# A change to a kernel

A Trainium2 kernel in Tile. Each change is traced through the code before it is run; then its result is given, and at the end why.

## The inputs

From the reference program:

~~~python
D_MODEL = 2048
BATCH = 1
SEQ = 256
DEPTH = 2
N_EVEN = (DEPTH + 1) // 2
N_ODD = DEPTH // 2
SSD_WIDTH = D_MODEL
SSD_HEAD_DIM = 64
SSD_HEADS = SSD_WIDTH // SSD_HEAD_DIM
SSD_GROUPS = 4
SSD_STATE = 128
SSD_CONV = 4
SSD_CHUNK = 256
SSD_CONV_DIM = SSD_WIDTH + 2 * SSD_GROUPS * SSD_STATE
ATT_HEADS = 16
ATT_HEAD_DIM = 128
ATT_WIDTH = ATT_HEADS * ATT_HEAD_DIM
MOBA_BLOCK = 256
MOBA_TOPK = 3
MOBA_Q_CHUNK = 64
ROPE_THETA = 500000.0
ROPE_DIM = ATT_HEAD_DIM // 4
_Z_END = SSD_WIDTH
_XBC_END = _Z_END + SSD_CONV_DIM
_DT_END = _XBC_END + SSD_HEADS
_Q_END = _DT_END + ATT_WIDTH
_K_END = _Q_END + ATT_WIDTH
_V_END = _K_END + ATT_WIDTH
IN0_WIDTH = _V_END + ATT_WIDTH
SPLITS0 = (_Z_END, _XBC_END, _DT_END, _Q_END, _K_END, _V_END)
MIX0_WIDTH = SSD_WIDTH + ATT_WIDTH
S5_WIDTH = D_MODEL
S5_GROUP = 16
S5_GROUPS = S5_WIDTH // S5_GROUP
S5_STATE = 64
S5_SCAN_CHUNK = 128
S5_C_STD = 0.5
DEEPNORM_ALPHA = (2 * DEPTH) ** 0.25
DEEPNORM_BETA = (8 * DEPTH) ** -0.25
~~~

The reference program's inputs, by name, type and shape:

~~~text
x: float32 [1, 256, 2048]
in0_w: float32 [1, 2048, 13344]
conv_w: float32 [1, 4, 3072]
conv_b: float32 [1, 3072]
dt_bias: float32 [1, 32]
a_log: float32 [1, 32]
ssd_d: float32 [1, 32]
ssd_norm_g: float32 [1, 2048]
out0_w: float32 [1, 4096, 2048]
in1_w: float32 [1, 2048, 4096]
s5_lam_re: float32 [1, 128, 64]
s5_lam_im: float32 [1, 128, 64]
s5_log_dt: float32 [1, 128]
s5_b_re: float32 [1, 128, 64, 16]
s5_b_im: float32 [1, 128, 64, 16]
s5_c_re: float32 [1, 128, 16, 64]
s5_c_im: float32 [1, 128, 16, 64]
s5_d: float32 [1, 2048]
glu_w: float32 [1, 2048, 4096]
out1_w: float32 [1, 2048, 2048]
ln_g: float32 [2, 2048]
ln_b: float32 [2, 2048]
~~~

## The kernel

This version passes the check below. Parts that the changes do not touch are left out, as marked.

~~~python
import math
from collections import deque
from contextlib import ExitStack
import numpy as np
import concourse.bass as bass
from concourse import mybir
F32 = mybir.dt.float32
F32R = mybir.dt.float32r
AF = mybir.ActivationFunctionType
OP = mybir.AluOpType
PSUM = bass.MemoryType.PSUM
DRAM = bass.MemoryType.DRAM
P = 128
S = 256
D = 2048
KT = D // P
UK = 2
CU = KT // UK
# ... lines 19 to 25 stand in the diff
NEG = -1e30
SCALE = 128.0 ** -0.5
MAGIC = 12582912.0
PI_C1 = 6.28125
PI_C2 = float(np.float16(2 * math.pi - PI_C1))
PI_C3 = 2 * math.pi - PI_C1 - PI_C2
PI_LIM = 3.1415925
SLOT = np.array([[8 * (q // 4) + 4 * (q % 2) + 2 * ((q // 2 % 2) ^ h) + q // 2 % 2 for q in range(64)] for h in range(2)])
DUP = np.concatenate([SLOT[:, 4 * b : 4 * b + 4].reshape(-1) for b in range(16)])
GORDER = [16 * h + p + 8 * i for h in range(8) for p in range(8) for i in range(2)]
CONST = {}
PARAM = {}
def _fields(table, spec):
    at = 0
    for name, n in spec:
        table[name] = (at, at + n)
        at += n
    return at
NCONST = _fields(CONST, [("ident", 128), ("causal", 256), ("tril", 128), ("smask", 4),
# ... lines 45 to 74 left out
def _blocks(w0, w1, order):
    w0, w1 = (w.reshape(KT // 2, 2, P, 512)[order] for w in (w0, w1))
    pairs = [[w0[:, 0], w1[:, 1]], [w0[:, 1], w1[:, 0]]]
    return np.stack([np.concatenate(p, 2) for p in pairs], 1).reshape(-1, P, UK * 512)
def _layout(inp):
# ... lines 80 to 83 left out
    a["xt"] = np.ascontiguousarray(x.T.reshape(KT, P, S).transpose(1, 0, 2))
    a["xn"] = np.ascontiguousarray(x.reshape(2, P, 4, 512).transpose(2, 1, 0, 3))
    w = f["in0_w"][0]
    z, xs, b, c, dt = w[:, :2048], w[:, 2048:4096], w[:, 4096:4608], w[:, 4608:5120], w[:, 5120:5152]
    q, k, v, g = (w[:, 5152 + 2048 * i : 7200 + 2048 * i] for i in range(4))
    perm = np.concatenate([np.r_[0:16, 32:48, 16:32, 48:128] + 128 * h for h in range(16)])
    q, k = q[:, perm], k[:, perm]
    a["wdt"] = np.ascontiguousarray(dt.reshape(KT, P, 32).transpose(1, 0, 2))
    cols = [_chunk(b)] + [_chunk4(m) for m in (c, xs, z)]
    for h in range(4):
        cols += [(_chunk if i == 2 else _chunk4)(m[:, 512 * h : 512 * h + 512]) for i, m in enumerate((q, k, v, g))]
    a["wi0"] = np.concatenate(cols, 0)
    w = f["out0_w"][0].reshape(32, P, D)
    order = list(range(16, 28)) + list(range(16)) + list(range(28, 32))
    tail = list(range(16, 32)) + list(range(16))
    a["wo0"] = np.concatenate([_chunk(w[tail if c == 3 else order, :, 512 * c : 512 * c + 512].reshape(4096, 512)) for c in range(4)], 0)
    w = f["in1_w"][0]
    a["wi1"] = np.concatenate([_chunk(w[:, :512]), _chunk4(w[:, 512:2048]), _chunk(w[:, 2048:])], 0)
    gw = f["glu_w"][0]
# ... lines 103 to 109 stand in the diff
    pr = np.zeros((P, NPARAM), np.float32)
    def put(name, m):
        lo, hi = PARAM[name]
        pr[: m.shape[0], lo:hi] = m.reshape(m.shape[0], -1)
    ft = list(range(16, 24)) + list(range(16))
    put("convw", f["conv_w"][0].T.reshape(24, P, 4)[ft].transpose(1, 0, 2))
    put("convb", f["conv_b"][0].reshape(24, P)[ft].T)
    put("normg", f["ssd_norm_g"][0].reshape(16, P).T)
    put("ln0g", f["ln_g"][0].reshape(16, P).T)
    put("ln0b", f["ln_b"][0].reshape(16, P).T)
    put("ssdd", np.broadcast_to(f["ssd_d"][0], (P, 32)))
    put("dtb", f["dt_bias"][0][:, None])
    put("alog", f["a_log"][0][:, None])
    def two(m):
        m = np.broadcast_to(m, (128, 64))[GORDER]
        dup = np.concatenate([m[DUP].T, m[DUP].T], 0)
        nat = m.reshape(64, 2, 64).transpose(1, 0, 2).reshape(P, 64)
        pair = m[SLOT].transpose(0, 2, 1).reshape(P, 64)
        return np.concatenate([dup, nat, pair], 1)
# ... lines 129 to 141 left out
def trunk(tc, io, out):
    nc = tc.nc
    V, A, G, T = nc.vector, nc.scalar, nc.gpsimd, nc.tensor
# ... lines 145 to 148 left out
    with ExitStack() as top:
        enter = top.enter_context
        cst = enter(tc.tile_pool(name="cst", bufs=1))
        slot = enter(tc.tile_pool(name="slot", bufs=1))
        st = enter(tc.tile_pool(name="st", bufs=4))
        main = enter(tc.tile_pool(name="main", bufs=1, space=PSUM))
        dram = enter(tc.tile_pool(name="dram", bufs=1, space=DRAM))
        ct = cst.tile([P, NCONST], F32, name="consts")
        pt = cst.tile([P, NPARAM], F32, name="params")
        def C(name):
            lo, hi = CONST[name]
            return ct[:, lo:hi]
        def PR(name):
            lo, hi = PARAM[name]
            return pt[:, lo:hi]
        ident = C("ident")
        def aux():
            return auxp.tile([P, 512], F32, tag="aux", name=nm("aux"))
        def big(tag, shape, dt=F32):
            return slot.tile(shape, dt, tag=tag, name=nm(tag))
        units = []
        for name in ("wi0", "wo0", "wi1", "wglu", "wo1"):
            units += [io[name][i] for i in range(io[name].shape[0])]
        ready = {}
        special = {}
        nsplit = [0]
        early = {}
# ... lines 176 to 181 stand in the diff
            pin = ExitStack()
            if engine in line:
                pin.enter_context(tc.issue_after(line[engine].ins))
            return pin
        def chained(engine, f, *args, **kw):
            with inline(engine):
                ins = f(*args, **kw)
            line[engine] = ins
            return ins
        def split_high(n, raw, wh):
            with inline(A):
                ins = A.activation(wh, raw, AF.Copy)
            if A in line:
                line[A] = ins
            return ins
        def split(n, raw, wh, wl, high=None):
            high = high or split_high(n, raw, wh)
            with inline(V):
                low = V.tensor_tensor(wl, raw, wh.bitcast(F32), op=OP.subtract)
# ... lines 201 to 213 left out
                raw = st.tile([P, UK, 512], F32, tag="raw", name=nm("raw"))
# ... lines 215 to 241 left out
        def run(job):
            with ExitStack() as pin:
                for ins in splits.get(min(unit[0] + 2, nsplit[0] - 1), ()):
                    pin.enter_context(tc.issue_after(ins.ins))
                job()
        def pump(left):
            n = -(-len(jobs) // max(left, 1))
            for _ in range(n):
                run(jobs.popleft())
            if back:
                goal[1] += len(back) / max(goal[0] - unit[0], 1)
            while back and goal[1] >= 1.0:
                run(back.popleft())
                goal[1] -= 1.0
        def drain():
            while jobs:
                run(jobs.popleft())
        def finish():
            while back:
                run(back.popleft())
            goal[1] = 0.0
        def banks():
            turnno[0] += 1
            return [main.tile([P, 512], F32, tag=f"m{turnno[0] % 2}{o}", name=nm("main")) for o in range(2)]
        def xmm(ps, o, wpair, j, hk, start, stop, cs=slice(0, 2 * S), acc=None):
            (xh, xl), k = hk
# ... lines 268 to 275 stand in the diff
            if 0 in terms:
                T.matmul(ps[o].rearrange("p (a n) -> p a n", a=2), wh[:, j, sl], x2[:, :, k, :], start=start, stop=False,
                         skip_group_check=True)
            if 1 in terms:
                T.matmul(ps[o][:, 0:S], wl[:, j, sl], x2[:, 0, k, :], start=False, stop=stop, skip_group_check=True)
        def quads(t):
            return t.rearrange("p k (j n) -> p (k j) n", n=S)
        def product_pairs(hl, wide=None):
            ps = wide or banks()
            nu = CU if wide else CU // 2
            for u in range(nu):
                split_to(unit[0] + 3)
                wpair = ready.pop(unit[0])
                if not wide:
                    wpair = [quads(t) for t in wpair]
                nj, last = 2 if wide else 4, u == nu - 1
                steps = [(j, o) for j in range(nj) for o in range(len(ps))]
                if last:
                    steps = [(j, o) for o in range(len(ps)) for j in range(nj)]
                with inline(T):
                    for part in ([steps[:nj], steps[nj:]] if last else [steps]):
                        for terms, (j, o) in [(t, s) for t in ((0,), (1,)) for s in part]:
                            pairmm(ps, wpair, j, o, hl(u * nj + j), u == 0 and j == 0, last and j == nj - 1, terms)
# ... lines 299 to 304 left out
        def wmm(ps, u, nu, hl, wpair, late=None):
# ... lines 306 to 310 left out
            for terms in ((0, 2), (1,)) if late else ((0, 1, 2),):
                if late and terms == (1,):
                    late()
                for j, o in steps:
                    first, end = u == 0 and j == 0, u == nu - 1 and j == UK - 1
                    (xh, xl), k = hl(u * UK + j)
                    sl = slice(o * P, o * P + P)
                    for i in terms:
                        l, r = ((wh, xh), (wh, xl), (wl, xh))[i]
                        T.matmul(pv[o // 2][:, o % 2, :], l[:, j, sl], r[:, k, :],
                                 start=first and i == 0 and o % 2 == 0, stop=end and i == 2 and o % 2 == 1,
                                 skip_group_check=True)
        def product(kind, hl, nu=CU, prelude=None, late=None):
            ps = banks()
            for u in range(nu):
# ... lines 326 to 331 left out
                else:
                    last = u == nu - 1
                    steps = [(j, o) for o in range(2) for j in range(UK)] if last else [(j, o) for j in range(UK) for o in range(2)]
                    for j, o in steps:
                        xmm(ps, o, wpair, j, hl(u * UK + j), u == 0 and j == 0, last and j == UK - 1)
# ... lines 337 to 339 left out
        def product_pair(hl, between, after):
            pss = [banks(), banks()]
            for lo, hi in ((0, CU - 2), (CU - 2, CU)):
                for n, ps in enumerate(pss):
                    for u in range(lo, hi):
                        split_to(unit[0] + 3)
                        wpair = ready.pop(unit[0])
                        for j in range(UK):
                            for o in range(2):
                                xmm(ps, o, wpair, j, hl(u * UK + j), u == 0 and j == 0, u == CU - 1 and j == UK - 1)
                        unit[0] += 1
                        pump(hi - 1 - u)
                    if hi == CU:
# ... lines 353 to 355 left out
        def product_apart(hl, nu, nk, after, mid=None, spare=None):
# ... lines 357 to 367 left out
            for o in range(2):
                parted = 2 if spare and o == 1 else 0
                for i in range(nk - parted):
                    split_to(min(base + i + 3, base + nk + 3))
                    u = nu - nk + i
                    with ExitStack() as pin:
                        if mid and o == 1 and i == nk - 2:
                            pin.enter_context(tc.issue_after(mid().ins))
# ... lines 376 to 378 left out
                if parted:
# ... lines 380 to 382 left out
                    for cs, acc in ((slice(0, S), None), (slice(S, 2 * S), part)):
                        for u, j in steps:
                            xmm(ps, o, ready[base + u - nu + nk], j, hl(u * UK + j), acc is not None and (u, j) == steps[0],
                                (u, j) == steps[-1], cs, acc)
# ... lines 387 to 393 left out
        def transpose4(dst, srcs):
            for i, s in enumerate(srcs):
                end = T.transpose(dst[:, i * P : i * P + P], s, ident)
            return end
# ... lines 398 to 401 left out
        def warm(n, z=idle):
            px, m = aux(), min(z.shape[1], P)
            for i in range(n):
                T.matmul(px[:m, 0 : z.shape[1]], z[:, 0:m], z, start=i == 0, stop=i == n - 1)
# ... lines 406 to 415 left out
        auxp = ax.enter_context(tc.tile_pool(name="auxp", bufs=4, space=PSUM))
        with ExitStack() as l0:
            wk = l0.enter_context(tc.tile_pool(name="wk", bufs=1))
            pp = l0.enter_context(tc.tile_pool(name="pp", bufs=1))
            def a4(shape, dt=F32):
                return wk.tile(shape, dt, tag="a4", bufs=6, name=nm("a4"))
            def b3(shape):
                return wk.tile(shape, F32, tag="b3", bufs=4, name=nm("b3"))
            def c2(shape):
                return wk.tile(shape, F32, tag="c2", bufs=3, name=nm("c2"))
# ... lines 426 to 436 left out
            for i in range(1, CU):
# ... lines 438 to 451 left out
            def dt_mm():
                wdt = a4([P, KT, 32])
                nc.sync.dma_start(wdt, io["wdt"])
                wdp = wk.tile([P, KT, 64], F32R, tag="a4", bufs=6, name="wdp")
# ... lines 456 to 458 left out
                for k in range(KT):
                    T.matmul(pdt, wdp[:, k, :], xh[:, k, :], start=k == 0, stop=False, skip_group_check=True)
                    T.matmul(pdt[:32], wdp[:, k, 0:32], xl[:, k, :], start=False, stop=k == KT - 1, skip_group_check=True)
# ... lines 462 to 465 left out
            def dt_jobs():
# ... lines 467 to 503 left out
                def turn():
                    sx, na, e, r = h["d"]
                    u, w2, pl, dtv = h["e"]
                    px = aux()
                    for t in range(2):
                        T.transpose(px[:, t * 32 : t * 32 + 32], dtv[:, t * P : t * P + P], ident[:32, :32])
                        T.transpose(px[:, 64 + t * 32 : 96 + t * 32], r[:, t * P : t * P + P], ident[:32, :32])
                    A.activation(dts.rearrange("p t h -> p (t h)"), px[:, 0:64], AF.Copy)
                    A.activation(cums.rearrange("p t h -> p (t h)"), px[:, 64:128], AF.Copy)
# ... lines 513 to 515 left out
            def conv_jobs(ps, ft, f0, acc):
                def tap(f, p):
                    def go():
                        src = c2([P, S])
                        joined(src, p)
                        A.activation(acc[:, f, :], src, AF.Identity, bias=cb[:, ft + f : ft + f + 1], scale=cw[:, ft + f, 3:4])
                        for k in (2, 1, 0):
                            sh = 3 - k
                            V.scalar_tensor_tensor(acc[:, f, sh:], src[:, : S - sh], cw[:, ft + f, k : k + 1], acc[:, f, sh:],
                                                   op0=OP.mult, op1=OP.add)
                    return go
                jobs.extend([tap(f0 + o, p) for o, p in enumerate(ps)])
            def silu_job(dst, acc):
                jobs.append(lambda: A.activation(dst, acc, AF.Silu))
            bT = a4([P, 4, S])
            cT = a4([P, 4, S])
            acc = a4([P, 4, S])
            conv_jobs(product_pairs(xpair, [aux() for _ in range(4)]), 0, 0, acc)
            silu_job(bT, acc)
            jobs.append(dt_mm)
            with tc.issue_after(lastraw[0].ins):
                nc.sync.dma_start(ct, io["consts"])
            dts_todo = deque(dt_jobs())
            acc = a4([P, 4, S])
            for i in range(2):
                conv_jobs(product_pairs(xpair), 4, 2 * i, acc)
                if i == 0:
                    jobs.append(dts_todo.popleft())
            silu_job(cT, acc)
            fmem = cf0[:, 1, :]
            cbm = fmem[:, 0:1536].rearrange("p (g n) -> p g n", g=4)
            def cb_job(gs):
                def go():
                    pxs = [aux() for g in gs]
                    for px, g in zip(pxs, gs):
                        T.matmul(px[:, 0:256], bT[:, g, 0:P], cT[:, g, :], start=True, stop=True)
                        T.matmul(px[:, 256:384], bT[:, g, P:S], cT[:, g, P:S], start=True, stop=True)
                    for px, g in zip(pxs, gs):
                        V.tensor_tensor(cbm[:, g, 0:128], px[:, 0:128], C("tril"), op=OP.mult)
                        A.activation(cbm[:, g, 128:256], px[:, 128:256], AF.Copy)
                        V.tensor_tensor(cbm[:, g, 256:384], px[:, 256:384], C("tril"), op=OP.mult)
# ... lines 557 to 596 left out
            def table_jobs():
# ... lines 598 to 602 left out
                def parts():
# ... lines 604 to 649 left out
                return [parts, norms, parts2, weights, power(1, 0, 0), power(2, 1, 0), signed] + [qpower(i) for i in (3, 2, 1, 0)]
            turns = []
            def phasor_job(b):
                def go():
                    with tc.issue_after(turns[-1].ins):
                        phasors(b)
                return go
            def phasors(b):
                sl = slice(4 * b, 4 * b + 4)
                cs, p0, p1 = (c2([P, 2, 4, 64]) for _ in range(3))
                G.memset(cs[:, 0, :, 0:1], 1.0)
                G.memset(cs[:, 1, :, 0:1], 0.0)
                for i in range(2):
                    G.tensor_copy(cs[:, i, :, 1], phi[:, i, sl])
                n = 1
                while n < 64:
                    m = min(n, 63 - n)
                    for i, p in enumerate((p0, p1)):
                        G.tensor_tensor(p[:, :, :, 0:m], cs[:, :, :, 1 : m + 1],
                                        cs[:, i, :, n : n + 1].unsqueeze(1).to_broadcast([P, 2, 4, m]), op=OP.mult)
                    G.tensor_tensor(cs[:, 0, :, n + 1 : n + 1 + m], p0[:, 0, :, 0:m], p1[:, 1, :, 0:m], op=OP.subtract)
                    G.tensor_tensor(cs[:, 1, :, n + 1 : n + 1 + m], p0[:, 1, :, 0:m], p1[:, 0, :, 0:m], op=OP.add)
                    n *= 2
                nc.gpsimd.dma_start(wb[b][:, 1280:1792].rearrange("p (a n) -> p a n", a=2), cs.rearrange("p a q c -> p a (q c)"))
            pend = []
            def block_jobs(b):
                h = {}
                gs = slice(8 * b, 8 * b + 8)
                def bars():
                    with tc.issue_after(lastraw[0].ins):
                        loads()
                    wides()
                def loads():
                    bc = h["bc"] = pp.tile([P, 4, 8, 16], F32, tag="bc", name=nm("bc"))
                    nc.sync.dma_start(bc.rearrange("p a g m -> p (a g m)"), io["s5bc"][b].rearrange("p a g m -> p (a g m)"))
                    bt = h["bt"] = pp.tile([P, 2, 4, 64], F32, tag="bt", bufs=2, name=nm("bt"))
                    nc.sync.dma_start(bt.rearrange("p r a n -> p (r a n)"), io["s5bt"][b])
                    lt = h["lt"] = pp.tile([P, 4, 2, 64], F32, tag="lt", bufs=2, name=nm("lt"))
# ... lines 688 to 691 left out
                def wides():
                    bc = h["bc"]
                    bb = h["bb"] = pp.tile([P, 8, 16, 4], F32, tag="bb", bufs=2, name=nm("bb"))
# ... lines 695 to 700 left out
                def fcs():
                    bc = h["bc"]
                    ft = h["ft"] = pp.tile([P, 8, 16, 4], F32, tag="ft", bufs=2, name=nm("ft"))
# ... lines 704 to 710 left out
                def ets():
# ... lines 712 to 714 left out
                    for r, dst in enumerate((et, te)):
# ... lines 716 to 723 left out
                def pes():
                    pk = hk["pk"] = aux()
                    for n, d in enumerate((pend.pop(), h)):
# ... lines 727 to 751 left out
            with tc.issue_after(lastraw[0].ins):
# ... lines 753 to 757 left out
            goal[0] = unit[0] + 4 * CU
            xs = cf0[:, 0, :].rearrange("p (t n) -> p t n", t=2)
            held = deque()
            def xs_jobs(j):
                xT, acc = a4([P, 4, S]), a4([P, 4, S])
                for i in range(2):
                    conv_jobs(product_pairs(xpair), 8 + 4 * j, 2 * i, acc)
                silu_job(xT, acc)
# ... lines 766 to 781 left out
            def head_jobs(k):
# ... lines 783 to 807 left out
                def apply():
                    y = d["y"] = aux()
                    for at, n in ((0, 256), (256, 128)):
                        for p in range(2):
                            for i in range(2):
                                h = 2 * (k - 1 + p) + i
                                yo = y[64 * i : 64 * i + 64, p * S + (256 - n) : p * S + S]
                                T.matmul(yo, xs[:, at // 256, 64 * h : 64 * h + 64], d[p][:, i, at : at + n],
                                         start=at == 0 and p == 0, stop=at > 0 and p == 1, skip_group_check=True)
# ... lines 817 to 833 left out
            def rms_job():
                px = aux()[:, 0:S]
                T.matmul(px, ones, ssq, start=True, stop=True)
                V.tensor_scalar(ssq, px, 1.0 / D, EPS, op0=OP.mult, op1=OP.add)
# ... lines 838 to 850 left out
            for j in range(4):
# ... lines 852 to 854 left out
                if j == 0:
                    jobs.extend(held)
                    goal[0] = unit[0] + 6 * CU
# ... lines 858 to 875 left out
            def attn_jobs(g, qT, kT, v, sg):
                for hp in range(2):
                    hold = {}
                    def score(i, hp=hp, hold=hold):
                        def go():
                            h = 2 * hp + i
                            if i == 0:
                                hold["sn"] = b3([P, 2, 384])
                                hold["mx"] = wk.tile([P, 4], F32, tag="mx", bufs=2, name=nm("mx"))
                                hold["sm"] = wk.tile([P, 4], F32, tag="sm", bufs=2, name=nm("sm"))
                            sn, mx, sm = hold["sn"], hold["mx"], hold["sm"]
                            px = aux()
                            T.matmul(px[:, 0:128], qT[:, h, 0:P], kT[:, h, 0:P], start=True, stop=True)
                            T.matmul(px[:, 128:384], qT[:, h, P:S], kT[:, h, :], start=True, stop=True)
                            m0, m1 = mx[:, 2 * i : 2 * i + 1], mx[:, 2 * i + 1 : 2 * i + 2]
                            V.tensor_tensor_reduce(out=sn[:, i, 0:128], in0=px[:, 0:128], in1=C("causal")[:, 128:256], scale=-SCALE,
                                                   scalar=-NEG, op0=OP.add, op1=OP.min, accum_out=m0)
                            V.tensor_tensor_reduce(out=sn[:, i, 128:384], in0=px[:, 128:384], in1=C("causal"), scale=-SCALE,
# ... lines 894 to 912 left out
                    def pv(hp=hp, hold=hold):
                        pT = hold["pT"]
                        px = aux()
                        for i in range(2):
                            h = 2 * hp + i
                            hs = slice(h * P, h * P + P)
                            po = px[:, i * S : i * S + S]
# ... lines 920 to 927 left out
                        V.tensor_tensor(sv, px.rearrange("p (i n) -> p i n", i=2), sv, op=OP.mult)
# ... lines 929 to 931 left out
            for g in range(4):
# ... lines 933 to 939 left out
                if g == 0:
# ... lines 941 to 945 left out
                    goal[0] = unit[0] + 13 * CU + 6 * CU
# ... lines 947 to 977 left out
            ps = product("x", mixhl, 2 * CU, prelude=lambda u: drain() if u == 4 else None)
            x1[0] = big("D", [P, 2, D])
            jobs.append(lambda ps=ps: res0(a4([P, 2, 512]), ps, 0, (0, 1)))
            for j in range(1, 3):
                ps = product("x", mixhl, 2 * CU)
# ... lines 983 to 993 left out
        with ExitStack() as lt:
            tp = lt.enter_context(tc.tile_pool(name="tp", bufs=1))
            keep[0], keep[1] = tp, range(unit[0] + 2 * CU - NKEEP, unit[0] + 2 * CU)
# ... lines 997 to 1003 left out
            def turn(t, f0):
# ... lines 1005 to 1007 left out
                px = tail[t, f0] = aux()
                with inline(T):
                    end = line[T] = transpose4(px, [x1n[:, t, f * P : f * P + P] for f in range(f0, f0 + 4)])
                return end
            def shifted(t, f0, engine=A):
                px = tail[t, f0]
                vt = tail[t, f0] = tp.tile([P, 4, P], F32, tag="vt", bufs=2, name=nm("vt"))
                for i in range(4):
                    f = f0 + i
                    g, b = PR("ln0g")[:, f : f + 1], PR("ln0b")[:, f : f + 1]
                    if engine is V:
                        chained(V, V.tensor_scalar, vt[:, i, :], px[:, i * P : i * P + P], g, b, op0=OP.mult, op1=OP.add)
                    else:
                        chained(A, A.activation, vt[:, i, :], px[:, i * P : i * P + P], AF.Identity, bias=b, scale=g)
            def parted(t, f0):
                pv = tail[t, f0].rearrange("p f (c s) -> p f s c", s=4)
                hv, lv = (x1t[n][:, f0 : f0 + 4, P * t : P * t + P].rearrange("p f (s c) -> p f s c", s=4) for n in "hl")
                chained(A, A.activation, hv, pv, AF.Copy)
                return lambda: chained(V, V.tensor_tensor, lv, pv, hv.bitcast(F32), op=OP.subtract)
            def sums(ps, t):
# ... lines 1028 to 1041 left out
            def after0(ps, t):
                lastps[t] = ps
                if t == 0:
                    sums(ps, 0)
                    norm(0)
            def mid():
                for f in (0, 4, 8, 12):
                    end = turn(0, f)
                return end
            product_apart(tailhl, 2 * CU, NKEEP, after0, mid)
# ... lines 1052 to 1056 left out
            sums(lastps[1], 1)
# ... lines 1058 to 1070 left out
            def x1part(ps, t, us):
                xh, xl = x1t["h"], x1t["l"]
                sl = slice(t * P, t * P + P)
                for u in us:
                    wh, wl = ready[base + u]
                    with inline(T):
                        for j in range(UK):
                            k = u * UK + j
                            for i, (l, r) in enumerate(((xh, wh), (xh, wl), (xl, wh))):
                                end = T.matmul(ps[t], l[:, k, sl], r[:, j, :], start=k == 0 and i == 0, stop=k == KT - 1 and i == 2)
                    line[T] = end
# ... lines 1082 to 1099 left out
            for u in range(CU):
                x1part(first1, 1, (u,))
                split_to(min(base + CU + u, base + CU + 3))
            unit[0] = base + CU
# ... lines 1104 to 1106 left out
        with ExitStack() as l1:
            wk = l1.enter_context(tc.tile_pool(name="wk1", bufs=2))
            scan = l1.enter_context(ExitStack())
            scanps = l1.enter_context(ExitStack())
            ws = scan.enter_context(tc.tile_pool(name="ws", bufs=2))
            sp = scanps.enter_context(tc.tile_pool(name="sp", bufs=1, space=PSUM))
            turnps = [lambda j: sp.tile([P, 2, 512], F32, tag=("enc", "dec")[j % 2], name=nm("turn"))[:, 0, :]]
            def w1(tag, shape, bufs=2, dt=F32):
                pool = ws if tag in ("ut", "um", "wt", "rt", "ys") else wk
                return pool.tile(shape, dt, tag=tag, bufs=bufs, name=nm(tag))
# ... lines 1117 to 1121 left out
            def u_first(ps):
                def go():
                    px = sp.tile([P, 2, 512], F32, tag="enc", name=nm("turn"))
                    uts = [w1("ut", [P, 2, S]) for i in range(2)]
                    for t in range(2):
                        row = w1(("p1", "p2")[t], [P, 2, 256]).rearrange("p a n -> p (a n)")
                        A.activation(row, ps[t], AF.Copy)
                        transpose4(px[:, t, :], [row[:, f * P : f * P + P] for f in range(4)])
                        pv = px[:, t, :].rearrange("p (f s c) -> p f s c", f=4, s=4)
# ... lines 1131 to 1159 left out
            def ssm(b):
# ... lines 1161 to 1173 left out
                def enc():
                    px = d["x"] = sp.tile([P, 2, 512], F32, tag="enc", name=nm("enc"))
                    wt, u = d["w"], um[b // 2]
                    for q in range(2):
                        for r in range(2):
                            for e, i, at in tiles:
                                a = 2 * q + e
                                T.matmul(px[64 * at : 64 * at + 64, i, r * 128 + q * 64 : r * 128 + q * 64 + 64],
                                         wt[64 * i : 64 * i + 64, a * P + 64 * r : a * P + 64 * r + 64],
                                         u[64 * i : 64 * i + 64, 4 * b2 + a, :], start=True, stop=True)
                def turned(src):
                    p1, p2 = w1("p1", [P, 2, 256]), w1("p2", [P, 2, 256])
                    for p, t in ((p1, d["cos"]), (p2, d["sin"])):
                        if src is None:
# ... lines 1188 to 1206 left out
                def dec():
                    wt, u, gt = d["w"], um[b // 2], d["g"]
                    py = d["y"] = sp.tile([P, 2, 512], F32, tag="dec", name=nm("dec"))
                    for q in range(2):
                        for part in range(3):
                            for e, i, at in tiles:
                                a = 2 * q + e
                                rows = slice(64 * at, 64 * at + 64)
                                o = py[64 * e : 64 * e + 64, at, q * 64 : q * 64 + 64]
                                if part == 0:
                                    rhs = u[rows, 8 + 2 * b2 + q, :] if e else u[rows, 4 * b2 + a, :]
                                    T.matmul(o, wt[rows, 1024 + 64 * a : 1088 + 64 * a], rhs, start=True, stop=False)
                                else:
                                    k = 512 + 256 * (part - 1) + 64 * (2 * i + q)
                                    n = 64 * (2 * i + q)
                                    T.matmul(o[:, 1:64], wt[rows, k : k + 64], gt[rows, part - 1, n : n + 63], start=False, stop=part == 2)
# ... lines 1223 to 1262 left out
            sg1 = wk.tile([P, 2, D], F32, tag="sg1", bufs=1, name="sg1")
            for j in range(8):
                if j == 0:
                    jobs.append(u_first(first1))
                elif j < 4:
                    def half(ps, i, j=j):
                        ut = w1("ut", [P, 2, S])
                        u_sum(ps, ut)
                        u_store(ut, j, i)
                    for i in range(2):
                        ps = product_pairs(x1pair)
                        jobs.append(lambda ps=ps, i=i, f=half: f(ps, i))
                else:
                    ps = product("x", x1hl)
                    jobs.append(lambda ps=ps, j=j: [A.activation(sg1[:, t, 512 * j - 2048 : 512 * j - 1536], ps[t], AF.Silu) for t in range(2)])
                if j == 0:
                    back.extend([lambda fs=fs: [f() for f in fs] for t, fs in sorted(steps.items())])
                    goal[0] = unit[0] + 7*CU+10
            def y5hl(k):
                return (y5["h"], y5["l"]), k
            y2 = big("CF", [P, 2, KT, S], F32R)
# ... lines 1284 to 1290 stand in the diff
                V.tensor_tensor(lo, pv, ho.bitcast(F32), op=OP.subtract)
            rest = lambda: None
            def residual(j, row):
                sl = slice(512 * j, 512 * j + 512)
                def part(r, op):
                    t = row()
                    nc.gpsimd.dma_start(t, lnrow(r)[:, sl])
                    xv = x1[:, :, sl]
                    return lambda: V.tensor_tensor(xv, xv, t.unsqueeze(1).to_broadcast([P, 2, 512]), op=op)
                return [part(0, OP.mult), part(1, OP.add)]
            def row1():
                return w1("p2", [P, 2, 256]).rearrange("p a n -> p (a n)")
            def glu_jobs(ps, j):
                d = {}
                def gate():
                    sb = w1("gt", [P, 2, 256])
                    t1 = d["t"] = w1("p1", [P, 2, 256])
                    for t in range(2):
                        A.activation(sb[:, t, :], ps[t][:, 256:512], AF.Sigmoid)
                    for t in range(2):
                        V.tensor_tensor(t1[:, t, :], ps[t][:, 0:256], sb[:, t, :], op=OP.mult)
                    V.tensor_tensor(t1, t1, sg1[:, :, 256 * j : 256 * j + 256], op=OP.mult)
                jobs.extend([gate, rest, rest, lambda: turned_in(2 * j, [d["t"][:, o, :] for o in range(2)])])
            def y2hl(k):
                return (y2h, y2l), k
            def scanned():
                finish()
                jobs.extend(residual(0, row1))
            product_pair(y5hl, scanned, glu_jobs)
            scan.close()
            scanps.close()
            gp = l1.enter_context(tc.tile_pool(name="gp", bufs=1, space=PSUM))
            turnps[0] = lambda j: gp.tile([P, 512], F32, tag="turn", name=nm("turn"))
            set0 = 1 - turnno[0] % 2
            NF = len(FAST)
            forms = l1.enter_context(tc.tile_pool(name="fa", bufs=1)).tile([P, 2, NF, 2, 2, P], F32R, name="forms")
            fx = l1.enter_context(tc.tile_pool(name="fx", bufs=1))
            def form_jobs():
# ... lines 1329 to 1335 stand in the diff
                def sums():
                    x = h["x"]
                    a11, a12, a21, a22 = x[:, :, 0, 0], x[:, :, 1, 0], x[:, :, 0, 1], x[:, :, 1, 1]
                    V.tensor_tensor(a22, a21, a22, op=OP.add)
                    V.tensor_tensor(a21, a11, a21, op=OP.subtract)
                    V.tensor_tensor(a11, a22, a11, op=OP.subtract)
                    V.tensor_tensor(a12, a12, a11, op=OP.subtract)
                def parts():
                    xv, hv, lv = (m.rearrange("p i f t n -> p (i f t n)") for m in (h["x"], forms[:, 0], forms[:, 1]))
                    A.activation(hv, xv, AF.Copy)
                    V.tensor_tensor(lv, xv, hv.bitcast(F32), op=OP.subtract)
                return [whole, sums, parts]
            def fast_unit(raws, fast, second):
                def go(n):
                    raw = st.tile([P, UK, 512], F32, tag="raw", name=nm("raw"))
                    lastraw[0] = nc.sync.dma_start(raw.rearrange("p k n -> p (k n)"), units[n])
                    wh, wl = (st.tile([P, UK, 512], F32R, tag=t, name=nm(t)) for t in ("wh", "wl"))
                    if not (fast and second):
                        raws[0] = raw
                        split(n, raw, wh, wl)
                        return
                    ra = raws[0]
                    ta, tb = (fx.tile([P, 2, 512], F32, tag="mix", bufs=2, name=nm("mix")) for _ in range(2))
                    V.tensor_tensor(ta, ra, raw[:, 1:2, :].to_broadcast([P, 2, 512]), op=OP.subtract)
                    V.tensor_tensor(tb[:, 0, :], ta[:, 1, :], ra[:, 0, :], op=OP.add)
                    V.tensor_tensor(tb[:, 1, :], raw[:, 0, :], tb[:, 0, :], op=OP.subtract)
                    got = [(wh, wl)]
                    A.activation(wh[:, 0, :], raw[:, 0, :], AF.Copy)
                    V.tensor_tensor(wl[:, 0, :], raw[:, 0, :], wh[:, 0, :].bitcast(F32), op=OP.subtract)
                    for t, pool, bufs in ((ta, fx, 2), (tb, st, 4)):
                        th, tl = (pool.tile([P, UK, 512], F32R, tag=tag, bufs=bufs, name=nm(tag)) for tag in ("wh", "wl"))
                        high = A.activation(th, t, AF.Copy)
                        low = V.tensor_tensor(tl, t, th.bitcast(F32), op=OP.subtract)
                        got.append((th, tl))
                    splits[n] = (high, low)
                    ready[n] = got
                    nsplit[0] += 1
                return go
# ... lines 1374 to 1380 stand in the diff
                    if start:
# ... lines 1382 to 1388 stand in the diff
                    return [m[:, j, :] for m in w]
                t = {}
                def tile(tag):
                    return w1(tag, [P, 2, 256]).rearrange("p a n -> p (a n)")
                def middle():
                    t["1"], t["3"] = tile("p1"), tile("gt")
                    A.activation(t["1"], ps["1"], AF.Copy)
                    t["2"] = tile("p1")
                def middle1():
                    V.tensor_tensor(t["2"], ps["6"], t["1"], op=OP.add)
                    V.tensor_tensor(t["3"], t["2"], ps["5"], op=OP.subtract)
                def middle2():
                    t["4"] = tile("gt")
                    V.tensor_tensor(t["2"], t["2"], ps["7"], op=OP.add)
                    V.tensor_tensor(t["4"], t["2"], ps["5"], op=OP.subtract)
                    if "x0" in t:
                        V.tensor_tensor(t["4"], t["4"], t["x0"], op=OP.add)
                def end():
                    V.tensor_tensor(t["4"], ps["x"], t["4"], op=OP.add)
                    A.activation(t["4"], t["4"], AF.Sigmoid)
                    V.tensor_tensor(t["3"], ps["3"], t["3"], op=OP.add)
                    A.activation(t["3"], t["3"], AF.Sigmoid)
                    V.tensor_tensor(t["1"], ps["2"], t["1"], op=OP.add)
                    V.tensor_tensor(t["2"], ps["4"], t["2"], op=OP.add)
                def gate(o):
                    def go():
                        y, s = t["12"[o]], t["34"[o]]
                        V.tensor_tensor(s, s, sg1[:, o, 512 * g : 512 * g + 512], op=OP.mult)
                        V.tensor_tensor(y, y, s, op=OP.mult)
# ... lines 1418 to 1424 stand in the diff
                    if fast:
                        n = FAST.index(pair)
                        s = {(k, o): [forms[:, m, n, k, o, :] for m in range(2)] for k in range(2) for o in range(2)}
                        b, ta, tb = b
                        parts = [("1", x[0, 0], sub(a, 0)), ("3", s[1, 0], sub(a, 1)), ("2", x[1, 0], sub(b, 0)),
                                 ("5", s[1, 1], sub(ta, 0)), ("7", s[0, 1], sub(ta, 1)),
                                 ("6", s[0, 0], sub(tb, 0)), ("4", x[1, 1], sub(tb, 1))]
# ... lines 1432 to 1438 stand in the diff
                    unit[0] += 2
                    if i == f0 - 1:
                        t["x0"] = fx.tile([P, 512], F32, tag="x0", name=nm("x0"))
                        A.activation(t["x0"], ps.pop("x"), AF.Copy)
                    if i == f1:
                        middle()
                        run(middle1)
                        run(middle2)
                    if extra:
                        run(extra.popleft())
                    pump(CU - 1 - i)
                end()
# ... lines 1451 to 1465 stand in the diff
            jobs.extend(residual(1, row1))
            first2 = product("x", y2hl)
        with ExitStack() as l2:
            tp = l2.enter_context(tc.tile_pool(name="tp2", bufs=1))
            tpp = l2.enter_context(tc.tile_pool(name="tpp", bufs=1, space=PSUM))
            keep[0], keep[1] = tp, range(unit[0] + 2 * CU, unit[0] + 3 * CU)
            gb1 = big("AB", [P, 2, D])
            nc.gpsimd.dma_start(gb1[:, 0, :], lnrow(2))
            nc.gpsimd.dma_start(gb1[:, 1, :], lnrow(3))
            def res1(ps, j, t):
                dst = x1[:, t, 512 * j : 512 * j + 512]
                V.scalar_tensor_tensor(dst, dst, ALPHA, ps[t], op0=OP.mult, op1=OP.add)
                V.bn_stats(st1[:, t, j, :], dst)
            for j in range(3):
                if j == 1:
                    for i in (2, 3):
                        jobs.extend(residual(i, lambda: tp.tile([P, 512], F32, tag="row", bufs=2, name=nm("row"))))
                ps = product("x", y2hl, prelude=lambda u: split_to(unit[0] + 3 + u) if j == 2 else None) if j else first2
                for t in range(2):
                    jobs.append(lambda ps=ps, j=j, t=t: res1(ps, j, t))
            def whole(t):
# ... lines 1487 to 1491 left out
                def piece(i):
                    def go():
                        sl = slice(576 * i, min(576 * i + 576, D))
                        xv = x1[:, t, sl]
                        if i == 3:
                            A.activation(xv, xv, AF.Identity, bias=mr[:, 3:4], scale=mr[:, 2:3])
                            G.tensor_tensor(xv, xv, gb1[:, 0, sl], op=OP.mult)
                            G.tensor_tensor(xv, xv, gb1[:, 1, sl], op=OP.add)
                        else:
                            V.scalar_tensor_tensor(xv, xv, mr[:, 0:1], gb1[:, 0, sl], op0=OP.subtract, op1=OP.mult)
                            V.scalar_tensor_tensor(xv, xv, mr[:, 2:3], gb1[:, 1, sl], op0=OP.mult, op1=OP.add)
                        (nc.sync if i % 2 else nc.scalar).dma_start(out[t * P : t * P + P, sl], xv)
                    return go
                return [first] + [piece(i) for i in (3, 0, 1, 2)]
            NB = 360
# ... lines 1507 to 1509 left out
            def scaled_row(i):
                def go():
                    sl = slice(NB * i, NB * i + NB)
                    A.activation(gn[:, i, :], gb1[:, 0, sl], AF.Copy, scale=-1.0)
                    V.tensor_tensor(xg[:, i, :], x1[:, 1, sl], gb1[:, 0, sl], op=OP.mult)
                return go
            def last():
# ... lines 1517 to 1519 left out
                def then(f, *args, **kw):
                    with ExitStack() as pin:
                        if chain:
                            pin.enter_context(tc.issue_after(chain[-1].ins))
# ... lines 1524 to 1536 left out
                with tc.issue_after(first.ins):
                    root = A.activation(mr[:, 3:4], mr[:, 2:3], AF.Sqrt)
                with tc.issue_after(root.ins):
# ... lines 1540 to 1558 left out
                for i in range(2):
                    sl = slice(NB * i, NB * i + NB)
                    A.activation(x1[:, t, sl], pf[i], AF.Copy, scale=mr[:, 2:3])
                    nc.scalar.dma_start(out[t * P : t * P + P, sl], x1[:, t, sl])
            ps_t = {}
            def after1(ps, t):
                ps_t[t] = ps
                if t == 0:
                    jobs.extend(whole(0) + [scaled_row(0), scaled_row(1)])
                else:
                    jobs.append(last)
            product_apart(y2hl, CU, CU, after1, spare=lambda: tpp.tile([P, 512], F32, name="part"))
# ... lines 1571 to 1585 left out
~~~

## The check

Each version is built for the chip and then run in the instruction-level simulator with its race detector on. The run must end, and the outputs must be finite and agree with the reference within bounds. A version can fail by a data race, a semaphore race, a deadlock, NaN or inf, wrong values, a read of memory that it has not written, or a refusal by the build. The simulator fills memory that was never written with NaN and refuses most reads of bytes that still belong to an earlier tile. Tile gives a tile its slot at its first write; tiles of one tag take their slots in the order in which the code first writes them, while other ready work may be reordered; a deadlock over slots is found when the kernel is built.

## Change 1, to the kernel above

~~~diff
--- before.py
+++ after.py
@@ -19,7 +19,7 @@
 ALPHA = 4.0 ** 0.25
 NKEEP = 6
 FAST = [2, 3]
-STEPS = {1: [0, 1, 2, 3, 4, 5, 6, 7], 2: [2, 3, 0, 1, 4, 5, 6, 7], 3: [2, 3, 0, 1, 4, 5, 6, 7]}
+STEPS = [0, 1, 4, 2, 3, 5, 6, 7]
 WARM0 = 10
 FIRST = 3
 EPS = 1e-5
@@ -103,7 +103,7 @@
     w = np.stack([gw[:, :512].reshape(D, 2, 256), gw[:, 2048:2560].reshape(D, 2, 256)], 2)
     first = [0, 1, 2, 3, 4, 5, 8, 9, 10, 11, 12, 13, 6, 7, 14, 15]
     w = _chunk(w.reshape(D, 1024))
-    blocks = [_blocks(gw[:, 512 * g : 512 * g + 512], gw[:, 2048 + 512 * g : 2560 + 512 * g], STEPS[g]) for g in (1, 2, 3)]
+    blocks = [_blocks(gw[:, 512 * g : 512 * g + 512], gw[:, 2048 + 512 * g : 2560 + 512 * g], STEPS) for g in (1, 2, 3)]
     a["wglu"] = np.concatenate([w[first]] + blocks, 0)
     a["wo1"] = _chunk(f["out1_w"][0])
     a["lnr"] = np.stack([f["ln_g"][0], f["ln_b"][0], f["ln_g"][1], f["ln_b"][1]])
@@ -176,6 +176,7 @@
         splits = {}
         keep = [None, range(0)]
         lastraw = [None]
+        lastmm = [None]
         room = {}
         line = {}
         def inline(engine):
@@ -268,8 +269,9 @@
             wh, wl = wpair
             sl = slice(o * P, o * P + P)
             for i, (l, r) in enumerate(((xh, wh), (xh, wl), (xl, wh))):
-                T.matmul((ps[o] if acc is None else acc)[:, cs], l[:, k, sl], r[:, j, cs], start=start and i == 0, stop=stop and i == 2,
+                end = T.matmul((ps[o] if acc is None else acc)[:, cs], l[:, k, sl], r[:, j, cs], start=start and i == 0, stop=stop and i == 2,
                          skip_group_check=True)
+            lastmm[0] = end
         def pairmm(ps, wpair, j, o, hk, start, stop, terms=(0, 1)):
             (x2, k), (wh, wl) = hk, wpair
             sl = slice(o * P, o * P + P)
@@ -1284,7 +1286,8 @@
             y2h, y2l = y2[:, 0], y2[:, 1]
             def turned_in(f0, rows):
                 px = turnps[0](f0 // 2)
-                transpose4(px, [rows[o][:, f * P : f * P + P] for f in range(2) for o in range(2)])
+                with tc.issue_after(lastmm[0].ins):
+                    transpose4(px, [rows[o][:, f * P : f * P + P] for f in range(2) for o in range(2)])
                 pv = px.rearrange("p (f s c) -> p f s c", f=4, s=4)
                 ho, lo = (y[:, f0 : f0 + 2, :].rearrange("p f (t c s) -> p (f t) s c", t=2, s=4) for y in (y2h, y2l))
                 A.activation(ho, pv, AF.Copy)
@@ -1329,7 +1332,7 @@
                 n = NF * 2 * S
                 h = {}
                 def whole():
-                    h["x"] = fx.tile([P, NF, 2, 2, P], F32, tag="mix", bufs=2, name="fsum")
+                    h["x"] = fx.tile([P, NF, 2, 2, P], F32, name="fsum")
                     xv, hv, lv = (m.rearrange("p i f t n -> p (i f t n)") if m is h["x"] else
                                   m[:, 2 * FAST[0] : 2 * FAST[0] + 2 * NF, :].rearrange("p k n -> p (k n)") for m in (h["x"], y5["h"], y5["l"]))
                     V.tensor_tensor(xv, hv.bitcast(F32), lv.bitcast(F32), op=OP.add)
@@ -1374,7 +1377,7 @@
             tags = {"1": f"m{set0}0", "x": f"m{set0}0", "5": f"m{set0}1", "6": f"m{1 - set0}0", "7": f"m{1 - set0}1", "2": "g0", "3": "g1", "4": "g2"}
             def glu_group(g, extra=()):
                 ps, extra = {}, deque(extra)
-                kinds = [k in FAST for k in STEPS[g]]
+                kinds = [k in FAST for k in STEPS]
                 f0, f1 = kinds.index(True), kinds.index(True) + NF - 1
                 def mm(name, x, w, last):
                     start = name not in ps
@@ -1382,7 +1385,7 @@
                         ps[name] = (main if tags[name][0] == "m" else gp).tile([P, 512], F32, tag=tags[name], name=nm("main" if tags[name][0] == "m" else "more"))
                     (xh, xl), (wh, wl) = x, w
                     for i, (l, r) in enumerate(((xh, wh), (xh, wl), (xl, wh))):
-                        T.matmul(ps[name], l, r, start=start and i == 0, stop=last and i == 2, skip_group_check=True)
+                        lastmm[0] = T.matmul(ps[name], l, r, start=start and i == 0, stop=last and i == 2, skip_group_check=True)
                 def act(k, t):
                     return [y5[n][:, k, t * P : t * P + P] for n in "hl"]
                 def sub(w, j):
@@ -1418,7 +1421,7 @@
                     return go
                 def half(i):
                     return lambda: turned_in(4 * g + 2 * i, [t["12"[o]][:, 256 * i : 256 * i + 256] for o in range(2)])
-                for i, (pair, fast) in enumerate(zip(STEPS[g], kinds)):
+                for i, (pair, fast) in enumerate(zip(STEPS, kinds)):
                     split_to(unit[0] + 3)
                     a, b = ready.pop(unit[0]), ready.pop(unit[0] + 1)
                     x = {(k, o): act(2 * pair + k, o) for k in range(2) for o in range(2)}
@@ -1432,7 +1435,7 @@
                         for name, xv, w in parts[1:] + parts[:1] if i == f0 > 0 else parts:
                             mm(name, xv, w, i == f1 and name in "1567")
                     else:
-                        for name in "x324" if i == CU - 1 or i < f0 else "234x":
+                        for name in "234x" if i > f1 and i < CU - 1 else "x324":
                             o, n = int(name in "4x"), int(name in "3x")
                             for k in range(2):
                                 mm(name, x[k, o], sub(a, k) if k == n else sub(b, n), k == 1 and (i == CU - 1 or name == "x" and i == f0 - 1))
@@ -1451,15 +1454,13 @@
                 jobs.extend([gate(0), gate(1), half(0), rest, half(1)])
             base = unit[0]
             for g in (1, 2, 3):
-                for i, pair in enumerate(STEPS[g]):
+                for i, pair in enumerate(STEPS):
                     raws = [None]
                     for k in range(2):
                         if pair in FAST:
                             special[base + 16 * g - 16 + 2 * i + k] = fast_unit(raws, True, k)
             whole, sums, parts = form_jobs()
-            run(whole)
-            run(sums)
-            glu_group(1, [parts])
+            glu_group(1, [whole, sums, parts])
             for g in (2, 3):
                 glu_group(g)
             turnno[0] += 1
~~~

### Trace

1. The hunks, in order.
- `STEPS` becomes one list `[0, 1, 4, 2, 3, 5, 6, 7]` for groups 1 to 3.
- `_blocks(..., STEPS)` gives the weight units that order in DRAM.
- `lastmm = [None]` is a new Python cell.
- `xmm` stores its last matmul in it.
- `turned_in` puts its transposes under `tc.issue_after(lastmm[0].ins)`, a TensorE ordering edge.
- `fsum` leaves tag "mix" of pool `fx` for a slot of its own, 2*2*2*128*4 = 4096 bytes per partition.
- `kinds`, the step loop and the `special` loop use the new list.
- `mm` stores each matmul in `lastmm`.
- The name order "234x" or "x324" gets a new condition.
- `whole` and `sums` become `extra` jobs of group 1 beside `parts`.

2. Order of data. `kinds` is F F F T T F F F, so `f0` = 3 and `f1` = 4. Host block i holds pair STEPS[i], the kernel multiplies it with `act(2 * pair + k, o)` from the same list, and `special[base + 16*g - 16 + 2*i + k]` marks i = 3, 4. So units base+6 to base+9 are fast in group 1. Could a fast unit have been split before `special` was filled? `product_pair` calls `split_to(unit[0] + 3)` with unit at most base-1, which reaches base+2 at most. Those units are plain, pairs 0 and 1.

3. Name order. i = 0, 1, 2 and 7 give "x324"; i = 5 and 6 give "234x". The old condition would give the same for this list. At i = 2, "x" ends with `name == "x" and i == f0 - 1`, is copied to `x0` and popped. At i = 3, `parts[1:] + parts[:1]` puts "1" last, in the same bank m{set0}0. At i = 4, `middle` copies "1" out. At i = 5, "x" is absent from `ps`, so it begins afresh with start. `middle2` adds `x0` back. Banks "2", "3", "4" start at i = 0 and get stop at i = 7; "1567" start at i = 3 and stop at i = 4. The sums are complete.

4. `x0` now occurs in all three groups. If the three share one slot, the write in group 2 follows `middle2` of group 1, traced earlier, so no wait points forward. If each has its own, 4096 bytes are added. With `fsum`, growth is at most 8 KiB. Visible large items: st 48 KiB, sg1 16, D 16, forms 8, y2 32. The place of y5 and the sizes of several tables are left out, so the total cannot be formed. No printed line shows an overflow.

5. Forms before use. `extra` is popped once per step after the matmuls: `whole` at i = 0, `sums` at i = 1, `parts` at i = 2. The first read of `forms` is at i = 3, `("3", s[1, 0], ...)`. So `parts` writes both halves first, and Tile orders that through the tile.

6. Why `fsum` matters. At i = 2, `split_to(base + 7)` traces the fast unit with `ta` and `tb` in "mix", before `parts` has read `h["x"]`. With two shared slots `tb` would need the slot of `fsum`. With a separate tag no such wait exists. `run` pins `parts` behind `splits[base+7]`; that split's `tb` high part needs a "wh" slot of `st`. Counting w4, w5, w6, w7, tb7, the fifth takes the slot of w4, freed by the matmuls of i = 2, already traced and independent of `forms`. This closes.

7. Is `lastmm[0]` set at the first `turned_in`? The `product("x", x1hl)` calls for j = 4 to 7 and `product_pair` both go through `xmm`, which assigns it before any glu job is pumped. The value is an instruction handle with `.ins`, as with `line[T] = end`.

8. The risk: does the new PE edge close a cycle over slots? Jobs of group g are gate(0), gate(1), half(0), rest, half(1). In the next group `pump(7 - i)` runs ceil(5/7) = 1 at i = 0, then 4/6, 3/5, 2/4 and 1/3, one each: half(0) at i = 2 and half(1) at i = 4. half(1) reads the old `t["1"]` and `t["2"]`, tag "p1", two slots. `middle` at i = 4 is traced just before it and needs those slots. So the A copy of bank "1" waits for the transposes of half(1). These must now follow the last matmul of i = 4.

9. Which matmul waits for `middle`? The next "x", in the bank of "1", first appears at i = 5. The matmuls of i = 4 need only banks already in use at i = 3, `forms`, the y5 tiles that `act` reads, and weights. The order mm(4), half(1) transposes, `middle`, x at i = 5 is free of a cycle. With the fast steps first, f1 = 1, "x" at i = 2 would have needed `middle`, which needs half(1) at i = 4, behind mm(4): that would have been a cycle. The new order avoids it in groups 2 and 3.

10. Further waits of half(1). Its "turn" bank must be freed by half(0)'s A and V instructions from i = 2, pinned behind `splits[base+7]` or its equivalent, which waits on mm(2) only. half(1)'s own A and V work is pinned behind the split of unit base+11 (relative to the group); its "wh" slot comes from w8, with the order w8, w9, tb9, w10, w11. That is freed by mm(4). Nothing there waits for `middle`. Gate jobs free both "gt" slots at i = 0 and 1, before `middle1` and `middle2` write new ones.

11. Group 1 and the end. `pump(0)` empties the queue before the last `after`, leaving gate, rest, rest, turned; these run at i = 0 to 3, so the old "p1" tile is freed before `middle` at i = 4. The gate reads banks m{1-set0}0 and 1 at i = 0; "6" and "7" first write them at i = 3. Group 3's five jobs plus two residual jobs go into `first2`; that loop's pump is among the lines left out, and the diff leaves these job counts alone.

12. Bank conflicts. `end()` reads "x", "3", "2", "4" before group 2 writes these tags at i = 0, through the slot release of one-buffer tags. The Trainium skill's PSUM page says that a start matmul clears the bits of its whole bank; each name here holds a bank alone, so no open group loses its bits.

13. Weighing. No ordering cycle, unwritten read or index mismatch follows from the printed lines. The riskiest new access is `transpose4` held behind `lastmm`, against the "p1" slots that `middle` needs; it closes because "x" returns only at i = 5 (`i > f1`). What remains open is up to 8 KiB of SBUF that cannot be summed. The forecast is that the version passes.

Verdict before the run: it passes the check (chance of passing: 83 in 100).

### Result

The version passed the check.

## Why change 1 passed

A near version deadlocked:

~~~text
DeadlockException: Deadlock detected!
Tile AB_2091_12607 (needed by I-12608, InstDMACopy from kernel.py::1474) is waiting for a slot of tag 'AB' of pool 'slot' (bufs=1); all of that tag's slots are held by AB_1603_9930.
Tile raw_1877_11557 (needed by I-11558, InstDMACopy from kernel.py::231) is waiting for a slot of tag 'raw' of pool 'st' (bufs=4); all of that tag's slots are held by raw_1847_11447, raw_1850_11453, raw_1860_11500, raw_1863_11506.
Tile mix_1854_11458 (needed by I-11460, InstTensorTensor from kernel.py::1363) is waiting for a slot of tag 'mix' of pool 'fx' (bufs=2); all of that tag's slots are held by fsum_11398, mix_1853_11457.
[cut]
~~~

From that version to this one:

~~~diff
--- before.py
+++ after.py
@@ -1333,5 +1333,5 @@
                 h = {}
                 def whole():
-                    h["x"] = fx.tile([P, NF, 2, 2, P], F32, tag="mix", bufs=2, name="fsum")
+                    h["x"] = fx.tile([P, NF, 2, 2, P], F32, name="fsum")
                     xv, hv, lv = (m.rearrange("p i f t n -> p (i f t n)") if m is h["x"] else
                                   m[:, 2 * FAST[0] : 2 * FAST[0] + 2 * NF, :].rearrange("p k n -> p (k n)") for m in (h["x"], y5["h"], y5["l"]))
~~~

The weakest place is `fsum` against the fast unit's staging tiles. At i = 2 `split_to(unit[0] + 3)` reaches base+7, whose `go` takes `ta` and `tb` from tag "mix" (bufs=2). `parts`, the last reader of `h["x"]`, is only the third `extra` job and is traced after that step's matmuls. `run` then pins it with `splits.get(min(unit[0] + 2, nsplit[0] - 1), ())`, most likely base+7, whose `(high, low)` are the last instructions reading `tb`. The body of `split_to` is not printed.

In the near version `fsum` shares "mix". The message shows `mix_1854_11458` waiting while `fsum_11398` and `mix_1853_11457` hold both slots. So `tb` waits for the release of `fsum`, that for `parts`, and `parts` for the split that reads `tb`. The waits on "raw" and "AB" are likely downstream.

`h["x"] = fx.tile([P, NF, 2, 2, P], F32, name="fsum")` removes the first link. The rule, from the code and the message: a slot must not wait on a reader pinned behind the slot's next user.

The kernel before the change shared the tag safely. `run(whole)` and `run(sums)` preceded the group, `parts` ran at i = 0, and the fast pair's tiles came at i = 1.

On a chip. No chip run of this version is shown, and a pass in the simulator leaves that open.

The trace in hindsight. Step 6 decided it: it found `ta` and `tb` traced before `parts`, the pin behind base+7, and the separate tag that removes the wait. Its slot order w4, w5, w6, w7, tb7 holds, so the "wh" slot is freed by the matmuls of i = 2. Steps 8 to 10 also hold: half(1) falls at i = 4 and "x" returns at i = 5.

The result settles step 4's open space total: the build found room. Steps 2, 6 and 10 rest on the unprinted body of `split_to`, and step 11 partly on left-out lines of `product_pair`. Step 9's cycle for the fast-first order was not run.

To carry over. When a job that last reads a tile is moved later in a software pipeline, check whether the tile's tag is reused by work traced earlier, and whether that job is pinned behind the reusing instructions.
